# A change to a kernel

A Trainium2 kernel in raw Bass. Each change is traced through the code before it is run; then its result is given, and at the end why.

## The inputs

From the reference program:

~~~python
D_MODEL = 2048
BATCH = 1
SEQ = 256
DEPTH = 1
D_MIX = D_MODEL
SB_HEAD_DIM = 64
SB_WIDTH = D_MIX // 4
SB_HEADS = SB_WIDTH // SB_HEAD_DIM
SSM_WIDTH = D_MIX // 4
SSM_GROUP_CH = 16
SSM_GROUPS = SSM_WIDTH // SSM_GROUP_CH
SSM_STATE = 64
DIFF_WIDTH = D_MIX - SB_WIDTH - SSM_WIDTH
DIFF_HEAD_DIM = 64
DIFF_V_DIM = 2 * DIFF_HEAD_DIM
DIFF_HEADS = DIFF_WIDTH // DIFF_V_DIM
IN_COLS = 3 * SB_WIDTH + SSM_WIDTH + 3 * DIFF_WIDTH
N_GROUPS = 4
EXPERTS_PER_GROUP = 8
N_EXPERTS = N_GROUPS * EXPERTS_PER_GROUP
TOP_K_IN_GROUP = 2
D_EXPERT = D_MODEL // 4
Q_BLOCK = 128
EPS = 1e-6
kernel_name = 'hybrid_sb_s5_diffattn_hmoe'
~~~

The reference program's inputs, by name, type and shape:

~~~text
x: float32 [1, 256, 2048]
norm_mix_g: float32 [1, 2048]
w_in: float32 [1, 2048, 5120]
sb_norm_g: float32 [1, 512]
ssm_lam_re: float32 [1, 32, 64]
ssm_lam_im: float32 [1, 32, 64]
ssm_b_re: float32 [1, 32, 64, 16]
ssm_b_im: float32 [1, 32, 64, 16]
ssm_c_re: float32 [1, 32, 16, 64]
ssm_c_im: float32 [1, 32, 16, 64]
ssm_d: float32 [1, 32, 16]
ssm_log_dt: float32 [1, 32]
ssm_w_glu: float32 [1, 512, 512]
ssm_b_glu: float32 [1, 512]
ssm_norm_g: float32 [1, 512]
diff_lq1: float32 [1, 64]
diff_lk1: float32 [1, 64]
diff_lq2: float32 [1, 64]
diff_lk2: float32 [1, 64]
diff_subln_g: float32 [1, 128]
w_out: float32 [1, 2048, 2048]
norm_ffn_g: float32 [1, 2048]
router_group_w: float32 [1, 2048, 4]
router_group_b: float32 [1, 4]
router_expert_w: float32 [1, 4, 2048, 8]
router_expert_b: float32 [1, 4, 8]
expert_w1: float32 [1, 32, 2048, 512]
expert_w3: float32 [1, 32, 2048, 512]
expert_w2: float32 [1, 32, 512, 2048]
final_norm_g: float32 [2048]
~~~

## The kernel

This version passes the check below. Parts that the changes do not touch are left out, as marked.

~~~python
import concourse.bass as bass
from concourse import mybir
from contextlib import ExitStack
import math
D = 2048
T = 256
P = 128
TB = T // P
DC = D // P
SBW = D // 4
SBH = SBW // 64
SSW = D // 4
SG, SN, SC = SSW // 16, 64, 16
ST = SG * SN // P
# ... lines 15 to 24 left out
UW = 4096
SLOTS_A = 2
SLOTS_B = 6
# ... lines 28 to 32 left out
BLOCKS = ([("u", 0, 3 * SBW)] + [("sbq", 0, 0), ("sbk", 0, SBW), ("sbv", 0, 2 * SBW)]
          + [(k, i, 3 * SBW + SSW + o * (D - SBW - SSW) + 512 * i)
             for i in range(2) for o, k in enumerate(("dfq", "dfk", "dfv"))])
NB = len(BLOCKS)
OUT_UNITS = [[(8 * half + c, o) for c in range(8)] for o, half in ((0, 0), (1, 0))]
OUT_UNITS += [[(8 + c, o) for c in range(4) for o in (0, 1)], [(c, 2) for c in range(8)],
              [(12 + c, o) for c in range(4) for o in (0, 1)]]
OUT_UNITS += [[(8 * half + c, o) for c in range(8)] for o, half in ((2, 1), (3, 0), (3, 1))]
UNITS_A = 2 * NB + len(OUT_UNITS)
ROWS = 8 * UNITS_A
BUFS = 4
def rows_done(part):
# ... lines 45 to 56 stand in the diff
          rg_w, rg_b, re_w, re_b, e_w1, e_w3, e_w2, final_g, out):
    F = mybir.dt.float32
    BF = mybir.dt.bfloat16
    I32 = mybir.dt.int32
    ALU = mybir.AluOpType
    ACT = mybir.ActivationFunctionType
# ... lines 63 to 65 left out
    with ctx:
        def sb(name, shape, dt=F):
            return ctx.enter_context(nc.sbuf_tensor(name, shape, dt))
        def sem(name):
            return ctx.enter_context(nc.semaphore(name))
        ring4_at = -(-nc.sbuf_base // 32) * 32
        ring4 = sb("ring4", [P, 4 * UW])
        reg_e = sb("reg_e", [P, 2 * UW])
        reg_x = sb("reg_x", [P, TB * D])
        reg_t_at = -(-nc.sbuf_base // 32) * 32
        reg_t = sb("reg_t", [P, DC * T])
        reg_y_at = -(-nc.sbuf_base // 32) * 32
# ... lines 78 to 83 stand in the diff
        reg_s = sb("reg_s", [P, 4096])
        reg_d_at = -(-nc.sbuf_base // 32) * 32
        reg_d = sb("reg_d", [P, 8192])
        selT = nc.alloc_sbuf_tensor_at("selT", [P, T], R, offset=reg_y_at + 4 * 3584)
        y_hi_t = nc.alloc_sbuf_tensor_at("y_hi_t", [P, D], R, offset=reg_d_at + 4 * 4096)
        y_lo_t = nc.alloc_sbuf_tensor_at("y_lo_t", [P, D], R, offset=reg_d_at + 4 * 6144)
        def slot(s):
            return ring4[:, s * UW:(s + 1) * UW] if s < 4 else reg_e[:, (s - 4) * UW:(s - 3) * UW]
# ... lines 92 to 95 left out
        def unit(s):
            return slot(s).rearrange("p (c n) -> p c n", n=512)
# ... lines 98 to 151 left out
        prow = sb("prow", [DC, 4, P])
        pcol = sb("pcol", [P, 64])
        g_mix, g_ffn = pcol[:, 0:16], pcol[:, 16:32]
        g_sb, g_ssm, b_gl, d_sk = (pcol[:, 32 + 4 * i:36 + 4 * i] for i in range(4))
        g_df = pcol[:, 48:49]
        spar = reg_s[0:ST, 1024:1024 + 3 * P].rearrange("p (k n) -> p k n", n=P)
        sw = sb("sw", [P, 24, ST])
        scol = sw[:, 19:24, :]
        pw = sb("pw", [P, 4, ST])
        dt2 = sb("dt2", [ST, 2])
        ki = sb("ki", [P, ST], I32)
        crT = sb("crT", [P, 2, ST, 32])
# ... lines 164 to 167 left out
        rw = sb("rw", [P, DC, 4 + NE])
        rbias = sb("rbias", [P, 4 + NE])
        g_rows = sb("g_rows", [P, DC])
        g_slot = lamv[:, 3, 0:QE]
        psb = [ctx.enter_context(nc.psum_tensor(f"ps{i}", [P, 512], F)) for i in range(8)]
        pj, at = psb[0:4], psb[4:8]
        def out_bank(o, b):
            return (pj[b], pj[2 + b], at[2 + b], pj[b])[o]
        ring_in = [sem(f"ring_in{i}") for i in range(SLOTS_B)]
        row_hi = sem("row_hi")
        row_lo = sem("row_lo")
        row_used = sem("row_used")
# ... lines 180 to 194 left out
        b_zero = sem("b_zero")
        gchain = sem("gchain")
        vchain = sem("vchain")
        achain = sem("achain")
        xsum = sem("xsum")
        xnorm_v = sem("xnorm_v")
# ... lines 201 to 206 stand in the diff
        pT_evac = sem("pT_evac")
        sp_done = sem("sp_done")
        sp_read = sem("sp_read")
        sT_done = sem("sT_done")
        bT_done = sem("bT_done")
        bT_evac = sem("bT_evac")
# ... lines 213 to 324 left out
        def x_piece(u):
            return xt[:, u % 2, :].rearrange("p (q c) -> p c q", c=DC)[:, 8 * (u // 2):8 * (u // 2) + 8, :]
# ... lines 327 to 337 left out
        def _(sp):
            for b in range(TB):
                sp.dma_start(xt[:, b, :], x_v[:, b, :]).then_inc(x_in[b], 16)
            sp.dma_start(spar[:, 0, :], lam_re.rearrange("l (j h) n -> (l j) (h n)", h=2)).then_inc(lam_in, 16)
            sp.dma_start(spar[:, 1, :], lam_im.rearrange("l (j h) n -> (l j) (h n)", h=2)).then_inc(lam_in, 16)
            sp.dma_start(dt2[:, :], log_dt.rearrange("l (j h) -> (l j) h", h=2)).then_inc(lam_in, 16)
            sp.dma_start(prow[:, 0, :], norm_mix_g.rearrange("l (c p) -> (l c) p", p=P)).then_inc(par_in, 16)
            sp.dma_start(prow[:, 1, :], norm_ffn_g.rearrange("l (c p) -> (l c) p", p=P)).then_inc(par_in, 16)
            for i, r in enumerate((sb_norm_g, ssm_norm_g, b_glu)):
                sp.dma_start(prow[4 * i:4 * i + 4, 2, :], r.rearrange("l (c p) -> (l c) p", p=P)).then_inc(par_in, 16)
            sp.dma_start(prow[12:16, 2, :], ssm_d.rearrange("l (q g) c -> (l q) (g c)", q=4)).then_inc(par_in, 16)
            sp.dma_start(prow[0:1, 3, :], subln_g).then_inc(par_in, 16)
            def later_parameters():
                for k, (cn, c) in enumerate(((cnat, c_re), (cnat2, c_im))):
                    cv = c.rearrange("l (q g) c n -> (l g c) q n", q=4)
                    for d in range(2):
                        sp.dma_start(cn[:, :, d, :], cv).then_inc(c_in, 16)
                for i, r in enumerate((lq1, lk1, lq2, lk2)):
                    sp.dma_start(lamv[:, i, :], r.broadcast_to([P, 64])).then_inc(lq_in, 16)
                for k in range(NG):
                    sp.dma_start(rw[:, :, NG + EPG * k:NG + EPG * (k + 1)],
                                 re_w[:, k].rearrange("l (c p) e -> p (l c) e", p=P)).then_inc(rw_in, 16)
                sp.dma_start(rw[:, :, 0:NG], rg_w.rearrange("l (c p) e -> p (l c) e", p=P)).then_inc(rw_in, 16)
                sp.dma_start(g_rows[:, :], norm_ffn_g.rearrange("l (p c) -> p (l c)", p=P)).then_inc(gr_in, 16)
                sp.dma_start(rbias[:, 0:NG], rg_b.broadcast_to([P, NG])).then_inc(rw_in, 16)
                sp.dma_start(rbias[:, NG:], re_b.rearrange("l g e -> l (g e)").broadcast_to([P, NE])).then_inc(rw_in, 16)
            for n in range(UNITS_A):
                s = n % SLOTS_A
                if n < 2 * NB:
                    c0 = BLOCKS[n // 2][2]
                    src = w_in_u[:, 8 * (n % 2):8 * (n % 2) + 8, c0:c0 + 512]
                else:
# ... lines 370 to 376 stand in the diff
                if n == 12:
                    sp.wait_ge(bu_done, ST)
                    for b in range(TB):
                        sp.dma_start(xt[:, b, :], x_v[:, b, :]).then_inc(x2_in, 16)
            def item(n_, e):
                for k in range(6):
                    s = slot_of(k)
                    sp.wait_ge(slot_free, n_ * 6 + k + 1)
                    w = (w1_v, w3_v, w2_v)[k // 2]
                    src = w[:, ds(e, 1), k % 2, :, :]
                    sp.dma_start(unit(s) if k < 4 else unit2(s), src.rearrange("p e c n -> p (e c) n")).then_inc(ring_in[s], 16)
            with sp.Fori(0, NE) as e:
                item(e, e)
            sp.wait_ge(rk_ready, 2)
            extra = sp.value_load(n_extra[0:1, 0:1], min_val=0, max_val=EXTRA - 1)
            with sp.If(extra > 0):
                with sp.Fori(0, extra) as x_:
                    item(x_ + NE, sp.value_load(ids[0:1, ds(x_, 1)], min_val=0, max_val=NE - 1))
            for k in range(2 * TB):
                sp.wait_ge(f_out, k + 1)
                w = slice(D // 2 * (k % 2), D // 2 * (k % 2) + D // 2)
                sp.dma_start(out_v[:, k // 2, w], xt[:, k // 2, w]).then_inc(f_st, 16)
            sp.wait_ge(f_st, 16 * 2 * TB)
        @block.gpsimd
        def _(g):
# ... lines 402 to 406 left out
            G = nc.gpsimd
            link(G.memset(ident[:], 0.0))
            pick_ident = G.affine_select(out=ident[:, :], in_=ident[:, :], compare_op=ALU.not_equal, fill=1.0, base=0,
                                         pattern=[[-1, P]], channel_multiplier=1)
            pick_ident.then_inc(cst, 1)
            for t, val in ((ones, 1.0), (tri_neg, -1.0), (ones_neg, -1.0), (ident_b, 0.0), (ones_b, 1.0),
                           (before_b, 1.0), (mask_b, 0.0), (smask_b, 0.0), (stack2, 0.0), (rowm, 1.0), (cmask, 1.0)):
                last = G.memset(t[:], val)
            link(last)
            def pick(t, pattern, base, cm, op, fill):
                return G.affine_select(out=t, in_=t, compare_op=op, fill=fill, base=base, pattern=pattern,
# ... lines 418 to 429 left out
            link(G.iota(iota_i, [[1, SLOT]], base=0, channel_multiplier=0))
            G.tensor_copy(iota_s[:, :], iota_i).then_inc(cst, 1)
            G.memset(bnat[:, :, :, :], 0.0).then_inc(b_zero, 1)
            g.wait_ge(b_zero, 1)
            for k, b in enumerate((b_re, b_im)):
                bv = b.rearrange("l (j h) n c -> (l h) n j c", h=2)
                for h in range(2):
# ... lines 437 to 462 stand in the diff
                G.tensor_tensor(piece(hr1, u), piece(hn, u), piece(hi, u), ALU.subtract).then_inc(h_r1, 1)
            def h_low(u):
                g.wait_ge(h_mid, u + 1)
                G.tensor_tensor(piece(lo, u), piece(hr1, u), piece(mid, u), ALU.subtract).then_inc(h_lo, 1)
            for u in range(2):
                h_rest(u)
# ... lines 469 to 471 left out
        def _(a):
            A = nc.scalar
            cp = ACT.Copy
            half = D // 2
            a.wait_ge(x_in[0], 16)
            A.activation(xn[:, 0, :], xt[:, 0, :], ACT.Square, accum_out=rmsc[:, 0:1]).then_inc(xsum, 1)
            a.wait_ge(x_in[1], 16)
            A.activation(xn[:, 1, 0:half], xt[:, 1, 0:half], ACT.Square, accum_out=rmsc[:, 14:15]).then_inc(xsum, 1)
            a.wait_ge(rstd_s, 1)
            A.activation(rmsc[:, 4:6], rmsc[:, 2:4], ACT.Sqrt).then_inc(achain, 1)
            a.wait_ge(rstd_s, 2)
# ... lines 483 to 508 stand in the diff
                a.wait_ge(row_used, 16 * (n_ + 1))
                for k in range(2):
                    src = pj[2 * (n_ % 2) + k]
                    if kind == "u":
                        last = A.activation(uT[:, 2 * k:2 * k + 2, :], v3(src[:, :], T), cp)
                    elif kind in ("sbq", "dfq"):
                        q = sq if kind == "sbq" else dq
                        last = A.activation(q[:, 4 * i + 2 * k:4 * i + 2 * k + 2, :], v3(src[:, :], T), cp, scale=QSCALE)
                    elif kind == "sbk":
                        for h in range(2):
                            rows = slice(64 * h, 64 * h + 64)
                            last = A.activation(sk[rows, 4 * k + h:4 * k + h + 3:2, :], v3(src[rows, :], T), cp)
                    elif kind == "dfk":
                        for h in range(2):
                            rows = slice(64 * h, 64 * h + 64)
                            last = A.activation(dk[rows, 4 * i + 2 * k:4 * i + 2 * k + 2, h, :], v3(src[rows, :], T), cp)
                    elif kind == "sbv":
                        last = A.activation(sv[:, k, :], src[:, :], cp)
                    else:
                        last = A.activation(dv[:, k, 512 * i:512 * i + 512], src[:, :], cp)
                last.then_inc(pj_evac, 1)
            evac(0)
            for n_ in range(8):
                k, q = n_ // 4, n_ % 4
                highs(rows_done(P_BT + n_))
                a.wait_ge(bT_done, n_ + 1)
                a.wait_ge(xnorm, 2)
                a.wait_ge(xnorm_v, 2)
                for i in range(4):
# ... lines 538 to 545 stand in the diff
            for q in range(4):
                a.wait_ge(sy_evac, q + 1)
                A.activation(uT[:, q, :], uT[:, q, :], ACT.Gelu_apprx_tanh).then_inc(gelu_s, 1)
            evac(4)
            highs(rows_done(P_GLU))
            for q in range(4):
# ... lines 552 to 556 left out
            highs(rows_done(P_SB))
            a.wait_ge(nsum, 1)
            A.activation(rstd_t, at[2][:, 0:T], ACT.Sqrt, scale=1.0 / SSW, bias=lam_s[:, 6:7]).then_inc(nrt, 1)
            for hp in range(SBH // 2):
                p = P_SB + 3 * hp
                highs(rows_done(p))
                a.wait_ge(z_done, hp + 1)
                for k in range(2):
                    A.activation(sp_a[:, k, :], at[k][:, 0:384], ACT.Abs).then_inc(z_abs, 1)
                a.wait_ge(z_abs, 6 * hp + 2)
                if hp == 0:
                    a.wait_ge(nrt, 1)
                A.activation(sp_e[:, :, :], sp_a[:, :, :], ACT.Exp, scale=-1.0).then_inc(z_abs, 2)
                a.wait_ge(z_abs, 6 * hp + 4)
                A.activation(sp_a[:, :, :], sp_e[:, :, :], ACT.Ln, bias=1.0).then_inc(z_abs, 2)
                highs(rows_done(p + 2))
                a.wait_ge(z_cum, hp + 1)
                if hp:
                    a.wait_ge(sbo_done, hp)
                for k in range(2):
                    last = A.activation(sb_w[:, k, :], at[k][:, 0:384], ACT.Exp)
                last.then_inc(z_w, 1)
# ... lines 579 to 585 stand in the diff
            a.wait_ge(ny, 1)
            a.wait_ge(sbo_evac, SBH // 2)
            A.activation(nrm_sq[:, :, :], yT[:, 0:4, :], ACT.Square).then_inc(nsq, 1)
            highs(rows_done(P_SBN))
            a.wait_ge(nsum, 2)
            A.activation(rstd_t, at[3][:, 0:T], ACT.Sqrt, scale=1.0 / SBW, bias=lam_s[:, 6:7]).then_inc(nrt, 1)
# ... lines 592 to 605 left out
            def df_copy(h):
                a.wait_ge(d_pv, h + 1)
                A.activation(yT[:, 8 + h, :], at[3][:, (h % 2) * T:(h % 2) * T + T], cp).then_inc(d_y, 1)
# ... lines 609 to 611 left out
            def df_roots(k):
                a.wait_ge(nsum, 3 + k)
                a.wait_ge(ny, 2 + k)
                for i in range(2):
                    last = A.activation(df_rt[:, 512 * i:512 * i + 512], at[i][:, :], ACT.Sqrt, scale=1.0 / P, bias=lam_s[:, 6:7])
                last.then_inc(nrt, 1)
            def y_high(k):
                if k == 0:
                    a.wait_ge(row_used, 16 * NB)
                a.wait_ge(ny, (2, 1, 3, 4)[k])
                A.activation(act_hi[:, 4 * k:4 * k + 4, :], yT[:, 4 * k:4 * k + 4, :], cp).then_inc(y_hi, 1)
            for h in range(4):
                highs(rows_done(P_DF + 3 * h))
# ... lines 625 to 636 stand in the diff
            for h in range(4, DFH):
                highs(rows_out(0) + 4 * (h - 4))
                df_exp(h)
                highs(rows_out(0) + 4 * (h - 3))
                df_copy(h)
                if h == 6:
                    y_high(2)
            df_squares(1)
            highs(rows_out(2) + 2)
            df_roots(1)
            highs(rows_out(3) + 2)
            y_high(3)
            def h_squares(k):
                a.wait_ge(h_add, TB * (k + 1))
                w = slice(512 * k, 512 * k + 512)
                for b in range(TB):
                    last = A.activation(hr1[:, b, w], xt[:, b, w], ACT.Square, accum_out=fin[:, 4 * b + k:4 * b + k + 1])
                last.then_inc(h_sq, 1)
            def h_evac(n_):
                a.wait_ge(tr_done, DC // 2 + n_ + 1)
                for k in range(2):
                    c = 2 * n_ + k
                    last = A.activation(h_T[:, c, :], pj[2 + n_ % 2][:, k * T:(k + 1) * T], cp, scale=g_ffn[:, c:c + 1])
                last.then_inc(tr_evac, 1)
            highs(rows_out(5))
            h_squares(0)
            h_squares(1)
            highs(rows_out(6))
# ... lines 665 to 667 left out
            highs(rows_out(6) + 4)
            h_evac(2)
            h_evac(3)
            highs(rows_out(7))
            h_evac(4)
            h_evac(5)
            highs(rows_out(8))
# ... lines 675 to 679 left out
            def h_high(u):
                if u < 2:
                    A.activation(piece(hn, u), x_piece(u), cp, scale=rmsc[:, 10 + u % 2:11 + u % 2]).then_inc(hn_s, 1)
                A.activation(piece(hi, u), x_piece(u), cp, scale=rmsc[:, 10 + u % 2:11 + u % 2]).then_inc(h_hi, 1)
            def h_middle(u):
                a.wait_ge(h_r1 if u < 2 else h_r1_v, u % 2 + 1)
                A.activation(piece(mid, u), piece(hr1, u), cp).then_inc(h_mid, 1)
# ... lines 687 to 698 left out
            def a_up(n_):
                a.wait_ge(slot_free, used(n_, 2))
                a.wait_ge(e_hT, n_ + 1)
                A.activation(a1, psb[0][:, :], cp).then_inc(e_a1, 1)
            def a_down(i_, n_, q):
                a.wait_ge(slot_free, used(n_, 6))
                a.wait_ge(e_comb, i_ * 8 + 1)
                for k in range(4):
                    A.activation(y_hi_t[64 * q:64 * q + 64, 512 * k:512 * k + 512],
                                 psb[3 + k // 2][64 * (k % 2):64 * (k % 2) + 64, :], cp).then_inc(e_yhi, 1)
# ... lines 709 to 721 left out
            for b in range(TB):
# ... lines 723 to 730 left out
        def _(v):
# ... lines 732 to 738 left out
            def exp_rows(dst, src, k, f, t, kint):
# ... lines 740 to 742 left out
                link(V.tensor_scalar(k, t, MAGIC, -126.0, ALU.subtract, ALU.max))
# ... lines 744 to 762 left out
            for i in range(2):
                w = slice(half * i, half * i + half)
                V.tensor_scalar(xn[:, 1, w], xt[:, 1, w], rmsc[:, 7:8], None, ALU.mult).then_inc(xnorm_v, 1)
            v.wait_ge(lam_in, 16 * 3)
            V.tensor_copy(spar[:, 2, :].rearrange("p (h n) -> p h n", h=2),
                          dt2[:, :].unsqueeze(2).broadcast_to([ST, 2, 64])).then_inc(sp_done, 1)
# ... lines 769 to 780 stand in the diff
            v.wait_ge(sp_read, 1)
            R = lambda i: sw[:, i, :]
            exp_rows(R(16), R(2), R(5), R(6), R(7), ki[:, :])
            link(V.tensor_tensor(R(2), R(0), R(16), ALU.mult))
            link(V.tensor_tensor(R(3), R(1), R(16), ALU.mult))
            exp_rows(R(4), R(2), R(5), R(6), R(7), ki[:, :])
            link(V.tensor_scalar(R(5), R(3), 1.0 / (2 * math.pi), MAGIC, ALU.mult, ALU.add))
            link(V.tensor_scalar(R(5), R(5), MAGIC, None, ALU.subtract))
# ... lines 789 to 813 left out
            link(V.tensor_scalar(R(10), R(10), 1.0, None, ALU.subtract))
# ... lines 815 to 820 left out
            link(V.tensor_tensor(R(16), R(16), R(17), ALU.subtract))
# ... lines 822 to 824 left out
            fre = scol[:, 3, :].unsqueeze(2).broadcast_to([P, ST, 32])
            fim = scol[:, 4, :].unsqueeze(2).broadcast_to([P, ST, 32])
# ... lines 827 to 830 left out
            for o, (f0, f1, op, sg) in enumerate(((fre, fim, ALU.subtract, 1.0), (fim, fre, ALU.add, -1.0))):
# ... lines 832 to 842 left out
            while w_ < T:
                pr = pw[:, 0, :].unsqueeze(2).broadcast_to([P, ST, w_])
                pi = pw[:, 1, :].unsqueeze(2).broadcast_to([P, ST, w_])
                er, ei = ph[:, 0, :, 0:w_], ph[:, 1, :, 0:w_]
                t1 = reg_d[:, 0:2048].rearrange("p (j t) -> p j t", j=ST)[:, :, 0:w_]
                t2 = reg_d[:, 2048:4096].rearrange("p (j t) -> p j t", j=ST)[:, :, 0:w_]
                V.tensor_tensor(t1, er, pr, ALU.mult)
                link(V.tensor_tensor(t2, ei, pi, ALU.mult))
                link(V.tensor_tensor(ph[:, 0, :, w_:2 * w_], t1, t2, ALU.subtract))
# ... lines 852 to 855 left out
                if w_ < T:
# ... lines 857 to 859 left out
                    link(V.tensor_tensor(pw[:, 0, :], pw[:, 2, :], pw[:, 3, :], ALU.subtract))
            def ph_b(k, j):
                return ph[:, k, j, :].unsqueeze(1).broadcast_to([P, 2, T])
            def s_tile(j):
# ... lines 864 to 868 left out
                V.tensor_tensor(vv[:, 0, :], ab[:, 0, 0, :], ab[:, 1, 1, :], ALU.subtract)
# ... lines 870 to 882 left out
                V.tensor_tensor(st[:, 1, :], df[:, 0, 1, :], df[:, 1, 0, :], ALU.subtract).then_inc(s_state, 1)
# ... lines 884 to 887 left out
            for j in range(ST):
# ... lines 889 to 909 left out
            for hp in range(SBH // 2):
                v.wait_ge(z_abs, 6 * hp + 6)
                if hp:
                    v.wait_ge(z_cum, hp)
# ... lines 914 to 918 left out
            link(V.tensor_tensor(lam_s[:, 4:5], lam_s[:, 2:3], lam_s[:, 3:4], ALU.subtract))
# ... lines 920 to 934 left out
            def df_diff(h):
# ... lines 936 to 943 left out
                V.scalar_tensor_tensor(df_a[:, 0:P], df_p0[:, 0:P], ri[:, 0:1], df_t[:, 0:P], ALU.mult, ALU.subtract)
                V.scalar_tensor_tensor(df_a[:, P:3 * P], df_p1[:, 0:T], ri[:, 2:3], df_t[:, P:3 * P],
                                       ALU.mult, ALU.subtract).then_inc(d_a, 1)
# ... lines 947 to 955 left out
            def y_low(k):
                v.wait_ge(y_hi, k + 1)
                w = slice(4 * k, 4 * k + 4)
                V.tensor_tensor(act_lo[:, w, :], yT[:, w, :], act_hi[:, w, :], ALU.subtract).then_inc(y_lo, 1)
# ... lines 960 to 973 left out
            v.wait_ge(x2_in, 16 * TB)
            for k in range(4):
                v.wait_ge(row_used, rows_out((5, 5, 6, 8)[k]))
                for b in range(TB):
                    w = slice(512 * k, 512 * k + 512)
                    V.tensor_tensor(xt[:, b, w], out_bank(k, b)[:, :], xt[:, b, w], ALU.add).then_inc(h_add, 1)
            v.wait_ge(tr_done, DC)
            for k in range(2):
                c = DC - 2 + k
                last = V.tensor_scalar(h_T[:, c, :], pj[3][:, k * T:(k + 1) * T], g_ffn[:, c:c + 1], None, ALU.mult)
            last.then_inc(tr_evac, 1)
# ... lines 985 to 993 left out
            for b in range(TB):
# ... lines 995 to 997 left out
            def along(ap, w):
                return ap.broadcast_to([P, TB, w])
            def first_hit(dst, src, mx, w):
                link(V.reduce_max(mx, src, axis=AX))
                link(V.tensor_tensor(r_tp[:, :, 0:w], src, along(mx, w), ALU.is_ge))
                link(V.tensor_tensor(r_tp[:, :, 0:w], r_tp[:, :, 0:w], r_desc[:, 0:w].unsqueeze(1).broadcast_to([P, TB, w]), ALU.mult))
                link(V.reduce_max(r_mx, r_tp[:, :, 0:w], axis=AX))
                link(V.tensor_tensor(dst, r_tp[:, :, 0:w], along(r_mx, w), ALU.is_equal))
            o4 = [P, TB, NG, EPG]
# ... lines 1007 to 1010 left out
            V.tensor_tensor(r_xg[:, :, 0:NG], lg[:, :, 0:NG], along(r_gm, NG), ALU.subtract)
# ... lines 1012 to 1016 left out
            V.tensor_tensor(r_xg[:, :, NG:NG + 1], r_m2, r_m1, ALU.subtract).then_inc(rt_m, 1)
# ... lines 1018 to 1025 left out
            V.tensor_scalar(pos, pos, 1.0, None, ALU.subtract).then_inc(rk_ready, 1)
            v.wait_ge(rk_ready, 1)
            def extra_items():
# ... lines 1029 to 1032 left out
                link(V.tensor_tensor(x_c, x_e, x_n, ALU.subtract))
                V.tensor_copy(n_extra, x_e[:, NE - 1:NE])
                o8, o9 = [P, EXTRA, NE], [P, TB, EXTRA, NE]
# ... lines 1036 to 1043 left out
                link(V.tensor_scalar(x_c, x_c, 1.0, float(SLOT), ALU.subtract, ALU.mult))
                link(V.tensor_tensor(x_q[:, :, :], pos, x_c.unsqueeze(1).broadcast_to([P, TB, NE]), ALU.add))
# ... lines 1046 to 1048 left out
                V.scalar_tensor_tensor(posx[:, :, NE:], iota_s[:, 0:EXTRA].unsqueeze(1).broadcast_to([P, TB, EXTRA]), -float(SLOT),
# ... lines 1050 to 1056 left out
            gfb = g_rows[:, :].unsqueeze(2).broadcast_to([P, DC, P])
            def select_slots(i_, n0, nq):
                ob3 = [P, nq, SLOT]
                for b in range(TB):
# ... lines 1061 to 1063 left out
            def select_weights(i_, n0, nq):
                ob3 = [P, nq, SLOT]
                v.wait_ge(e_sel, i_ + 1)
                for b in range(TB):
# ... lines 1068 to 1071 left out
            def h_low(u):
                v.wait_ge(h_mid, u + 1)
                V.tensor_tensor(piece(lo, u), piece(hr1, u), piece(mid, u), ALU.subtract).then_inc(h_lo_v, 1)
            def h_rest(u):
                v.wait_ge(h_hi, u + 1)
                V.scalar_tensor_tensor(piece(hr1, u), x_piece(u), rmsc[:, 10 + u % 2:11 + u % 2], piece(hi, u),
                                       ALU.mult, ALU.subtract).then_inc(h_r1_v, 1)
# ... lines 1079 to 1109 left out
            def v_down(n_, q):
                for k in range(4):
                    v.wait_ge(e_yhi, n_ * 4 + k + 1)
                    w = slice(512 * k, 512 * k + 512)
                    last = V.tensor_tensor(y_lo_t[64 * q:64 * q + 64, w], psb[3 + k // 2][64 * (k % 2):64 * (k % 2) + 64, :],
                                           y_hi_t[64 * q:64 * q + 64, w], ALU.subtract)
# ... lines 1116 to 1161 left out
            for b in range(TB):
# ... lines 1163 to 1172 left out
        def _(pe):
            M = nc.tensor.matmul
            TR = nc.tensor.transpose
            pe.wait_ge(cst, 1)
            for m in range(DC // 2):
                if m % 4 == 0:
# ... lines 1179 to 1185 stand in the diff
                        last = TR(pj[m % 4][:, k2 * T + b * P:k2 * T + b * P + P], xn[:, b, c * P:(c + 1) * P], ident[:, :])
                last.then_inc(tr_done, 1)
                if m == 1:
                    pe.wait_ge(par_in, 16 * 7)
                    for i in range(3):
                        TR(at[0][:, 16 * i:16 * i + 16], prow[:, i, :], ident[0:16, 0:16])
# ... lines 1192 to 1204 left out
                TR(at[2 + n_ % 2][:, 0:P], bnat[:, k, 4 * q:4 * q + 4, :].rearrange("p a c -> p (a c)"), ident[:, :]).then_inc(bT_done, 1)
            def c_transpose(k):
                if k == 0:
                    pe.wait_ge(c_in, 16 * 4)
                    pe.wait_ge(pT_evac, 1)
                    pe.wait_ge(sp_read, 1)
# ... lines 1211 to 1217 stand in the diff
                return last
# ... lines 1219 to 1226 stand in the diff
                if part % 8 == 0:
# ... lines 1228 to 1239 stand in the diff
                            last = products(banks[b][:, :], [t[:, b * P:(b + 1) * P] for t in x_], w, cc == 0, cc == DC - 1)
                    else:
                        for ct in range(4):
                            last = products(banks[ct // 2][:, (ct % 2) * T:(ct % 2) * T + T], [t[:, ct * P:(ct + 1) * P] for t in w], x_,
                                            cc == 0 and ct % 2 == 0, cc == DC - 1)
                    last.then_inc(row_used, 1)
            def s_in(j):
# ... lines 1247 to 1252 left out
                for k in range(2):
                    last = M(at[j % 2][:, k * T:(k + 1) * T], bpad[:, k, j, :], uT[:, j // 4, :], start=True, stop=True)
                last.then_inc(bu_done, 1)
            def s_y(j):
# ... lines 1257 to 1261 left out
                M(o, crT[:, 0, j, :], s_s[j % 2][:, 0, :], start=True, stop=False)
                last = M(o, crT[:, 1, j, :], s_s[j % 2][:, 1, :], start=False, stop=True)
                last.then_inc(sy_used, 1)
            def glu():
                pe.wait_ge(glu_in, 16)
                pe.wait_ge(gelu_s, 4)
                for co in range(4):
                    for c in range(4):
                        last = M(at[co // 2][:, (co % 2) * T:(co % 2) * T + T], glu_w[:, c, co * P:(co + 1) * P], uT[:, c, :],
                                 start=c == 0, stop=c == 3)
                    last.then_inc(glu_done, 1)
            def sums4(n_, bank):
                pe.wait_ge(nsq, n_)
                for q in range(4):
                    last = M(bank[:, 0:T], ones[:, :], nrm_sq[:, q, :], start=q == 0, stop=q == 3)
                last.then_inc(nsum, 1)
            def sb_scores(hp):
                if hp == 0:
                    pe.wait_ge(pj_evac, 4)
                    pe.wait_ge(glu_sig, 4)
                else:
                    pe.wait_ge(z_w, hp)
                for k in range(2):
                    h = 2 * hp + k
                    z = at[k]
                    M(z[:, 0:T], sk[:, h, 0:P], sq[:, hp, :], start=True, stop=True, skip_group_check=True)
                    M(z[:, T:T + P], sk[:, h, P:T], sq[:, hp, P:T], start=False, stop=True, skip_group_check=True)
                    M(z[:, 0:P], ident_b[:, :], smask_b[:, :], start=False, stop=True, skip_group_check=True)
                    last = M(z[:, T:T + P], ident_b[:, :], smask_b[:, :], start=False, stop=True, skip_group_check=True)
                last.then_inc(z_done, 1)
            def sb_cum(hp):
                pe.wait_ge(z_sp, hp + 1)
                for k in range(2):
                    z = at[k]
                    M(z[:, 0:T], tri_neg[:, :], sp_t[:, k, 0:T], start=False, stop=True, skip_group_check=True)
                    M(z[:, P:T], ones_neg[:, :], sp_t[:, k, T:T + P], start=False, stop=True, skip_group_check=True)
                    last = M(z[:, T:T + P], tri_neg[:, :], sp_t[:, k, T:T + P], start=False, stop=True, skip_group_check=True)
                last.then_inc(z_cum, 1)
            def sb_out(hp):
                pe.wait_ge(z_w, hp + 1)
                if hp:
                    pe.wait_ge(sbo_evac, hp)
                else:
                    pe.wait_ge(nrt, 1)
                for k in range(2):
                    h = 2 * hp + k
                    o = at[2][64 * k:64 * k + 64, :]
                    M(o[:, 0:T], sv[:, 0, 64 * h:64 * h + 64], sb_w[:, k, 0:T], start=True, stop=True)
                    last = M(o[:, P:T], sv[:, 1, 64 * h:64 * h + 64], sb_w[:, k, T:T + P], start=False, stop=True, skip_group_check=True)
                last.then_inc(sbo_done, 1)
            def df_scores(h):
# ... lines 1313 to 1315 left out
                if h == 4:
                    pe.wait_ge(pj_evac, NB - 1)
# ... lines 1318 to 1320 left out
                M(at[0][:, 0:2 * P], dq[:, h, 0:P], dk[:, h, :, 0:P], start=True, stop=False)
                M(at[0][:, 0:2 * P], ident_b[:, :], mask_b[:, :, :], start=False, stop=True)
                M(at[1][:, :], dq[:, h, P:T], dk[:, h, :, :], start=True, stop=True)
                M(at[1][:, :].rearrange("p (r k) -> p r k", r=2)[:, :, P:T], ident_b[:, :], mask_b[:, :, :],
                  start=False, stop=True, skip_group_check=True).then_inc(d_sc, 1)
# ... lines 1326 to 1332 left out
            def df_out(h):
                pe.wait_ge(d_aT, h + 1)
                if h == 4:
                    pe.wait_ge(pj_evac, NB)
# ... lines 1337 to 1339 left out
                M(o, dv[:, 0, h * P:(h + 1) * P], df_aT[:, 0:T], start=True, stop=True)
                M(o[:, P:T], dv[:, 1, h * P:(h + 1) * P], df_aT[:, T:T + P], start=False, stop=True,
                  skip_group_check=True).then_inc(d_pv, 1)
            def df_sums(k):
                pe.wait_ge(nsq, 3 + k)
                pe.wait_ge(d_exp, 4 * k + 4)
                for i in range(2):
                    last = M(at[i][:, :], ones[:, :], df_sq[:, 512 * i:512 * i + 512], start=True, stop=True)
                last.then_inc(nsum, 1)
            steps = [[] for _i in range(8 * NB)]
# ... lines 1350 to 1353 left out
            for k in range(ST + 2):
                if k < ST:
                    steps[S_STEP[k]].append((s_in, k))
                if k >= 2:
                    steps[S_STEP[k]].append((s_y, k - 2))
            steps[P_GLU].append((glu,))
            steps[P_SB].append((sums4, 1, at[2]))
            for hp in range(SBH // 2):
                p = P_SB + 3 * hp
                steps[p].append((sb_scores, hp))
                steps[p + 2].append((sb_cum, hp))
                steps[p + 3].append((sb_out, hp))
            steps[P_SBN].append((sums4, 2, at[3]))
            for h in range(4):
                p = P_DF + 3 * h
# ... lines 1369 to 1372 left out
            for part in range(8 * NB):
# ... lines 1374 to 1376 left out
            def out_rows(n_, which=range(8)):
                for i in which:
                    cc, o = OUT_UNITS[n_][i]
                    if cc == 0:
                        pe.wait_ge(*((pj_evac, NB - 1), (pj_evac, NB), (d_y, DFH), (h_add, 2))[o])
                    w = next_row()
                    pe.wait_ge(y_lo, cc // 4 + 1)
                    if n_ >= len(OUT_UNITS) - SLOTS_A and i == 7:
                        pe.sem_inc(slot_free, 1)
                    for b in range(TB):
                        last = products(out_bank(o, b)[:, :], [t[:, cc, b * P:(b + 1) * P] for t in (act_hi, act_lo)], w,
                                        cc == 0, cc == DC - 1)
                    last.then_inc(row_used, 1)
# ... lines 1390 to 1397 left out
            df_sums(1)
            out_rows(2, range(2, 8))
            out_rows(3)
            pe.wait_ge(ny, 4)
            pe.sem_inc(slot_free, 2)
            def h_transpose(k):
# ... lines 1404 to 1417 stand in the diff
                    for b in range(TB):
                        last = M(at[0][:, 36 * b:36 * b + 36], h_T[:, c, b * P:(b + 1) * P], rw[:, c, :],
                                 start=c == 0 and b == 0, stop=c == DC - 1, skip_group_check=True)
                if k == 3:
                    last.then_inc(rt_done, 1)
            out_rows(4)
# ... lines 1424 to 1432 left out
            pe.wait_ge(row_used, ROWS)
# ... lines 1434 to 1438 left out
            M(at[1][:, 0:NE], before_b[:, :], selb[:, 0, :], start=True, stop=True)
            M(at[1][:, NE:2 * NE], before_b[:, :], selb[:, 1, :], start=True, stop=False)
            M(at[1][:, NE:2 * NE], ones_b[:, :], selb[:, 0, :], start=False, stop=True)
            M(at[2][:, 0:NE], ones_b[:, :], selb[:, 0, :], start=True, stop=False)
            M(at[2][:, 0:NE], ones_b[:, :], selb[:, 1, :], start=False, stop=True).then_inc(rk_done, 1)
            pe.sem_inc(e_hT, 1)
            pe.sem_inc(e_comb, 1)
            def landed(n_, k):
                s = slot_of(k)
                base = 16 * (UNITS_A // SLOTS_A) if s < SLOTS_A else 0
                pe.wait_ge(ring_in[s], n_ * 16 + base + 16)
                return s
            def gather(i_, ns, first=False):
                pe.wait_ge(e_sel, i_ + 1)
                for c in range(DC):
# ... lines 1454 to 1460 left out
                    for part in (hi, mid, lo):
                        for b in range(TB):
                            last = M(psb[bank][:, (c % 4) * P:(c % 4) * P + ns], part[:, b, c * P:(c + 1) * P],
# ... lines 1464 to 1467 left out
            def gates(i_, nq):
                pe.wait_ge(e_selw, i_ + 1)
                for q in range(nq):
                    for b in range(TB):
                        for k in range(2):
                            last = M(psb[7][64 * k:64 * k + 64, q:q + 1], selW[:, b, q, :], ones[:, 0:1],
                                     start=b == 0 and q == 0, stop=b == 1, skip_group_check=True)
                last.then_inc(e_gs, 1)
            def up(n_, q, m, halves):
                for half in halves:
                    s = landed(n_, 2 * m + half)
                    for c in range(8):
                        cc = 8 * half + c
                        i = c % 2
                        last = M(psb[m][64 * i:64 * i + 64, :], xeT[:, cc, 64 * q:64 * q + 64], unit(s)[:, c, :],
                                 start=cc < 2, stop=cc >= DC - 2)
                    last.then_inc(slot_free, 1)
            def turn(n_):
                for m, (ready, src) in enumerate(((e_a1, a1), (e_a3, a3))):
                    pe.wait_ge(ready, n_ + 1)
                    for f in range(EC):
                        last = M(psb[2][:, 256 * m + 64 * f:256 * m + 64 * f + 64], src[:, f * P:(f + 1) * P], stack2[:, :],
                                 start=True, stop=True)
                last.then_inc(e_hT, 1)
            def down(n_):
                pe.wait_ge(e_h, n_ + 2)
                for half in range(2):
                    s = landed(n_, 4 + half)
                    for f in range(2):
                        for i in range(4):
                            last = M(psb[3 + i // 2][64 * (i % 2):64 * (i % 2) + 64, :], hT[:, 2 * half + f, :],
# ... lines 1499 to 1501 left out
            def combine(i_, ks):
                for k in ks:
# ... lines 1504 to 1507 left out
                    M(psb[6 + k % 2][:, :], selT[:, b * P:b * P + P], y_hi_t[:, w], start=True, stop=False)
                    M(psb[6 + k % 2][:, :], selT[:, b * P:b * P + P], y_lo_t[:, w], start=False, stop=True).then_inc(e_comb, 1)
            def slots_to_rows(i_):
                pe.wait_ge(e_gev, i_ * 4 + 4)
                for b in range(TB):
                    last = M(psb[5][:, b * P:b * P + P], selS[:, b, :, :].rearrange("p q s -> p (q s)"), ident_b[:, :],
# ... lines 1514 to 1583 left out
~~~

## The check

Each version is built for the chip and then run in the instruction-level simulator with its race detector on. The run must end, and the outputs must be finite and agree with the reference within bounds. A version can fail by a data race, a semaphore race, a deadlock, NaN or inf, wrong values, a read of memory that it has not written, or a refusal by the build. The simulator fills memory that was never written with NaN and refuses most reads of bytes that still belong to an earlier tile. The race detector takes semaphore waits and drains, with what follows from them, as order. Queue order serves between TensorE's matmuls and transposes, except in the row-tile case below; on another engine it does not order a compute instruction's write after an earlier compute instruction's read, whatever the distance. It also counts as data races, when nothing orders them, two engines on one PSUM bank and 32-partition quadrant, reads included; two matmuls from different row tiles of one tiling mode into one bank and quadrant; and two Pool instructions in which different Q7 cores both read or both write the same 16 partitions, the cores being counted from each operand's start partition. A wait on an engine's compute instruction covers its earlier compute instructions. Most reads of SBUF or PSUM bytes last written under another tensor's name are refused, padding included.

## Change 1, to the kernel above

~~~diff
--- before.py
+++ after.py
@@ -45,12 +45,14 @@
     return 2 * (part + 1)
 def rows_out(n):
     return 8 * (2 * NB + n)
+NAT = 5
+R0 = 16 * NAT
 P_BT = 8
-S_STEP = [20 + 3 * k // 2 for k in range(ST + 2)]
-P_GLU = S_STEP[-1] + 3
+S_STEP = [16 + 5 * k // 4 for k in range(ST + 2)]
+P_GLU = S_STEP[-1] + 4
 P_SB = P_GLU + 2
 P_SBN = P_SB + 3 * (SBH // 2) + 1
-P_DF = P_SBN + 1
+P_DF = P_SBN + 2
 P_DFN = P_DF + 14
 def build(nc, x, norm_mix_g, w_in, sb_norm_g, lam_re, lam_im, b_re, b_im, c_re, c_im, ssm_d, log_dt,
           w_glu, b_glu, ssm_norm_g, lq1, lk1, lq2, lk2, subln_g, w_out, norm_ffn_g,
@@ -78,6 +80,7 @@
         reg_y = sb("reg_y", [P, DC * T])
         R = mybir.dt.float32r
         act_hi = nc.alloc_sbuf_tensor_at("act_hi", [P, DC, T], R, offset=reg_t_at)
+        act_x = ring4[:, 2 * UW:3 * UW].rearrange("p (c t) -> p c t", t=T)
         act_lo = nc.alloc_sbuf_tensor_at("act_lo", [P, DC, T], R, offset=ring4_at + 4 * 2 * UW)
         w_hi = nc.alloc_sbuf_tensor_at("w_hi", [P, BUFS, 512], R, offset=ring4_at + 4 * 3 * UW)
         w_lo = nc.alloc_sbuf_tensor_at("w_lo", [P, BUFS, 512], R, offset=ring4_at + 4 * (3 * UW + BUFS * 512))
@@ -201,6 +204,8 @@
         tr_evac_v = sem("tr_evac_v")
         xnorm = sem("xnorm")
         rstd_s = sem("rstd_s")
+        x_hi = sem("x_hi")
+        x_lo = sem("x_lo")
         tr_done = sem("tr_done")
         tr_evac = sem("tr_evac")
         pT_done = sem("pT_done")
@@ -370,7 +375,10 @@
                     (c0, o), (c1, o1) = OUT_UNITS[n - 2 * NB][0], OUT_UNITS[n - 2 * NB][-1]
                     src = w_out_u[:, c0:c1 + 1, 512 * o:512 * o1 + 512]
                 if n >= SLOTS_A:
-                    sp.wait_ge(row_lo, 8 * (n - SLOTS_A + 1))
+                    if 8 * (n - SLOTS_A + 1) <= R0:
+                        sp.wait_ge(row_used, 8 * (n - SLOTS_A + 1))
+                    else:
+                        sp.wait_ge(row_lo, 8 * (n - SLOTS_A + 1) - R0)
                 sp.dma_start(slot(s).rearrange("p (c n) -> p c n", n=src.shape[-1]), src).then_inc(ring_in[s], 16)
                 if n == 1:
                     later_parameters()
@@ -437,26 +445,32 @@
                     g.dma_start(bnat[64 * h:64 * h + 64, k, :, 16 * h:16 * h + 16], bv[h]).then_inc(b_in, 16)
             G.memset(ph[:, 0, :, 0:1], 1.0)
             G.memset(ph[:, 1, :, 0:1], 0.0).then_inc(k_zero, 1)
-            row = [0]
+            row = [R0]
             def lows(done):
                 while row[0] < min(done + BUFS, ROWS):
                     i = row[0]
                     u, c = i // 8, i % 8
-                    g.wait_ge(row_hi, i + 1)
+                    g.wait_ge(row_hi, i - R0 + 1)
                     G.tensor_tensor(w_lo[:, i % BUFS, :], unit(u % SLOTS_A)[:, c, :], w_hi[:, i % BUFS, :], ALU.subtract).then_inc(row_lo, 1)
                     row[0] += 1
-                g.wait_ge(row_lo, row[0])
-            lows(rows_done(7))
+                g.wait_ge(row_lo, row[0] - R0)
+            def x_low(chunks):
+                for c in chunks:
+                    g.wait_ge(row_used, R0 - DC + c + 1)
+                    G.tensor_tensor(act_lo[:, c, :], act_x[:, c, :], act_hi[:, c, :], ALU.subtract).then_inc(x_lo, 1)
             g.wait_ge(k_zero, 1)
             g.wait_ge(cT_done, 2)
             link(G.memset(sk[64:128, 0:8:2, :], 0.0))
             G.memset(sk[0:64, 1:8:2, :], 0.0).then_inc(dk_zero, 1)
             g.wait_ge(dk_zero, 1)
-            lows(rows_done(S_STEP[-1]))
             g.wait_ge(sy_used, ST)
             link(G.memset(dk[64:128, :, 0, :], 0.0))
             G.memset(dk[0:64, :, 1, :], 0.0).then_inc(dk_zero, 1)
             g.wait_ge(dk_zero, 2)
+            g.wait_ge(x_hi, 1)
+            x_low(range(0, 12))
+            lows(R0)
+            x_low(range(12, DC))
             lows(ROWS)
             def h_rest(u):
                 g.wait_ge(h_hi, u + 1)
@@ -483,26 +497,24 @@
             for i in range(2):
                 w = slice(half * i, half * i + half)
                 A.activation(xn[:, 0, w], xt[:, 0, w], cp, scale=rmsc[:, 6:7]).then_inc(xnorm, 1)
-            row = [0]
+            row = [R0]
             def highs(done):
                 while row[0] < min(done + BUFS, ROWS):
                     i = row[0]
                     u, c = i // 8, i % 8
                     if c == 0:
                         a.wait_ge(ring_in[u % SLOTS_A], 16 * (u // SLOTS_A + 1))
-                    if i >= BUFS:
+                    if i - R0 >= BUFS:
                         a.wait_ge(row_used, i - BUFS + 1)
                     A.activation(w_hi[:, i % BUFS, :], unit(u % SLOTS_A)[:, c, :], cp).then_inc(row_hi, 1)
                     row[0] += 1
             a.wait_ge(pT_evac, 1)
-            for n_ in range(DC // 2):
+            for n_ in range(0, DC // 2, 2):
                 a.wait_ge(tr_done, n_ + 1)
                 for k in range(2):
                     c = 2 * n_ + k
-                    last = A.activation(act_hi[:, c, :], pj[n_ % 4][:, k * T:(k + 1) * T], cp, scale=g_mix[:, c:c + 1])
+                    last = A.activation(act_x[:, c, :], pj[n_ % 4][:, k * T:(k + 1) * T], cp, scale=g_mix[:, c:c + 1])
                 last.then_inc(tr_evac, 1)
-                if n_ >= 4:
-                    highs(n_ - 3 - BUFS)
             def evac(n_):
                 kind, i, _c = BLOCKS[n_]
                 highs(16 * (n_ + 1))
@@ -538,8 +550,14 @@
                     last = A.activation(bpad[:, k, 4 * q + i, :], at[2 + n_ % 2][:, 0:P], cp, scale=rowm[:, i:i + 1])
                 last.then_inc(bT_evac, 1)
             a.wait_ge(dk_zero, 1)
-            for n_ in (1, 2, 3):
-                evac(n_)
+            evac(1)
+            a.wait_ge(tr_evac_v, DC // 4)
+            a.wait_ge(tr_evac, DC // 4)
+            for k in range(4):
+                last = A.activation(act_hi[:, 4 * k:4 * k + 4, :], act_x[:, 4 * k:4 * k + 4, :], cp)
+            last.then_inc(x_hi, 1)
+            evac(2)
+            evac(3)
             highs(rows_done(S_STEP[-1]))
             a.wait_ge(s_state, ST)
             a.dma_start(glu_w[:, :, :], w_glu.rearrange("l (c p) n -> p (l c) n", p=P)).then_inc(glu_in, 16)
@@ -579,7 +597,7 @@
                 highs(rows_done(p + 3))
                 a.wait_ge(sbo_done, hp + 1)
                 A.activation(yT[:, hp, :], at[2][:, 0:T], cp).then_inc(sbo_evac, 1)
-                if hp == 0:
+                if hp == 1:
                     a.wait_ge(dk_zero, 2)
                     evac(5)
             evac(6)
@@ -625,12 +643,13 @@
                 df_exp(h)
                 highs(rows_done(P_DF + 3 * h + 3))
                 df_copy(h)
-                if h == 1:
+                if h == 2:
                     evac(7)
             df_squares(0)
             evac(8)
             highs(rows_done(P_DFN))
             df_roots(0)
+            highs(16 * NB)
             y_high(0)
             evac(9)
             y_high(1)
@@ -769,12 +788,11 @@
             v.wait_ge(pT_done, 1)
             V.tensor_copy(pcol[:, 0:49], at[0][:, 0:49]).then_inc(pT_evac, 1)
             v.wait_ge(pT_evac, 1)
-            for n_ in range(DC // 2):
-                v.wait_ge(tr_evac, n_ + 1)
+            for n_ in range(1, DC // 2, 2):
+                v.wait_ge(tr_done, n_ + 1)
                 for k in range(2):
                     c = 2 * n_ + k
-                    last = V.scalar_tensor_tensor(act_lo[:, c, :], pj[n_ % 4][:, k * T:(k + 1) * T], g_mix[:, c:c + 1],
-                                                  act_hi[:, c, :], ALU.mult, ALU.subtract)
+                    last = V.tensor_scalar(act_x[:, c, :], pj[n_ % 4][:, k * T:(k + 1) * T], g_mix[:, c:c + 1], None, ALU.mult)
                 last.then_inc(tr_evac_v, 1)
             v.wait_ge(sT_done, 1)
             V.tensor_copy(sw[:, 0:3, :], at[1][:, 0:3 * ST].rearrange("p (k j) -> p k j", j=ST)).then_inc(sp_read, 1)
@@ -1179,7 +1197,7 @@
                     pe.wait_ge(xnorm, m // 4 + 1)
                     pe.wait_ge(xnorm_v, m // 4 + 1)
                 if m >= 4:
-                    pe.wait_ge(tr_evac_v, m - 3)
+                    pe.wait_ge(tr_evac if m % 2 == 0 else tr_evac_v, (m - 4) // 2 + 1)
                 for k2 in range(2):
                     for b in range(TB):
                         c = 2 * m + k2
@@ -1211,7 +1229,7 @@
                 for q in range(4):
                     last = TR(at[k][:, P * q:P * q + P], (cnat, cnat2)[k][:, q, :, :].rearrange("p d n -> p (d n)"), ident[:, :])
                 last.then_inc(cT_done, 1)
-            row = [0]
+            row = [R0]
             def products(out, lhs, rhs, first, last_):
                 for i, (p, q) in enumerate(((0, 0), (0, 1), (1, 0))):
                     last = M(out, lhs[p], rhs[q], start=first and i == 0, stop=last_ and i == 2, skip_group_check=True)
@@ -1219,8 +1237,24 @@
             def next_row():
                 i = row[0]
                 row[0] += 1
-                pe.wait_ge(row_lo, i + 1)
+                pe.wait_ge(row_lo, i - R0 + 1)
                 return w_hi[:, i % BUFS, :], w_lo[:, i % BUFS, :]
+            def native_row(n_, cc, banks):
+                u = 2 * n_ + cc // 8
+                if cc % 8 == 0:
+                    pe.wait_ge(ring_in[u % SLOTS_A], 16 * (u // SLOTS_A + 1))
+                if n_ == 0:
+                    pe.wait_ge(tr_evac if cc // 2 % 2 == 0 else tr_evac_v, cc // 4 + 1)
+                w = unit(u % SLOTS_A)[:, cc % 8, :]
+                if BLOCKS[n_][0] == "sbv":
+                    for b in range(TB):
+                        last = M(banks[b][:, :], act_x[:, cc, b * P:(b + 1) * P], w, start=cc == 0, stop=cc == DC - 1,
+                                 skip_group_check=True)
+                else:
+                    for ct in range(4):
+                        last = M(banks[ct // 2][:, (ct % 2) * T:(ct % 2) * T + T], w[:, ct * P:(ct + 1) * P], act_x[:, cc, :],
+                                 start=cc == 0 and ct % 2 == 0, stop=cc == DC - 1, skip_group_check=True)
+                return last
             def project(part):
                 n_ = part // 8
                 kind = BLOCKS[n_][0]
@@ -1228,12 +1262,16 @@
                     if n_ >= 2:
                         pe.wait_ge(pj_evac, n_ - 1)
                     elif n_ == 0:
-                        pe.wait_ge(tr_evac_v, DC // 2 - 2)
+                        pe.wait_ge(tr_evac, 3)
+                        pe.wait_ge(tr_evac_v, 3)
                 banks = pj[2 * (n_ % 2):2 * (n_ % 2) + 2]
                 for cc in (2 * (part % 8), 2 * (part % 8) + 1):
+                    if n_ < NAT:
+                        native_row(n_, cc, banks).then_inc(row_used, 1)
+                        continue
                     w = next_row()
-                    if n_ == 0:
-                        pe.wait_ge(tr_evac_v, cc // 2 + 1)
+                    if n_ == NAT:
+                        pe.wait_ge(x_lo, cc + 1)
                     x_ = act_hi[:, cc, :], act_lo[:, cc, :]
                     if kind in ("sbv", "dfv"):
                         for b in range(TB):
@@ -1404,14 +1442,14 @@
                 pe.wait_ge(h_add, TB * (k + 1))
                 for m in (2 * k, 2 * k + 1):
                     if m >= 2:
-                        pe.wait_ge(tr_evac, DC // 2 + m - 1)
+                        pe.wait_ge(tr_evac, DC // 4 + m - 1)
                     for k2 in range(2):
                         for b in range(TB):
                             c = 2 * m + k2
                             last = TR(pj[2 + m % 2][:, k2 * T + b * P:k2 * T + b * P + P], xt[:, b, c * P:(c + 1) * P], ident[:, :])
                     last.then_inc(tr_done, 1)
             def h_logits(k):
-                pe.wait_ge(tr_evac, DC // 2 + 2 * k + 2)
+                pe.wait_ge(tr_evac, DC // 4 + 2 * k + 2)
                 if k == 0:
                     pe.wait_ge(rw_in, 16 * 7)
                 for c in range(4 * k, 4 * k + 4):
~~~

### Trace

1. Hunks in order.
   - Constants: `NAT = 5`, `R0 = 80`. `S_STEP` runs 16..37 (ST = 16), giving `P_GLU` = 41, `P_SB` = 43, `P_SBN` = 56, `P_DF` = 58, `P_DFN` = 72.
   - `act_x`: a view of `ring4` slot 2, on the bytes of `act_lo` (16·256·4 B = one unit).
   - Semaphores `x_hi`, `x_lo`.
   - SP: ring waits move to `row_used`, then to `row_lo` minus R0.
   - Pool: `lows` starts at 80; new `x_low`; two early `lows` calls go.
   - ACT: `highs` starts at 80; evacuates even transpose pairs; new `act_hi` copies; evac(5) and evac(7) move; `highs(16 * NB)` is added.
   - V: evacuates odd pairs.
   - PE: transpose waits, `native_row`, `project`, and the later `tr_evac` constants.

2. Transposes. PE at m=4 waits `tr_evac` 1 (pair 0, pj[0]); m=5 waits `tr_evac_v` 1; m=6 and m=7 wait 2. ACT takes n_=0,2,4,6 on banks 0 and 2, V takes 1,3,5,7 on banks 1 and 3, each behind `tr_done` n_+1. No bank is shared by the two engines. V lost its `tr_evac` waits, but its last trip waits `tr_done` 8, so PE's reads of `xn` still precede V's later work. `g_mix` is read after `pT_evac` on both engines.

3. Does block 0 overwrite an unread bank? Part 0 waits 3 and 3, so pairs 4 and 5 (pj[0], pj[1]) are out. Pairs 6 and 7 (pj[2], pj[3]) are covered before block 1, because chunks 12..15 of block 0 wait value 4 on both semaphores. The chunk waits match the producers: cc=0 waits `tr_evac` 1, cc=2 `tr_evac_v` 1, cc=14 `tr_evac_v` 4.

4. `native_row` legality. Both operands are fp32 SBUF, the moving width is 256 or 512 columns, and the output is one bank. For ct=1 `start` is false at cc=0. The Trainium skill's PSUM page says a first_mm clears the bits over the whole bank, so the second half finds clear bits and overwrites, then accumulates. That is right, since ct=0 is issued first.

5. Ring. For n=2..11 SP waits `row_used` 8(n-1): n=2 waits 8, n=11 waits 80, so PE's reads of the old unit are complete. For n=12 it waits `row_lo` 8, which is row 87, the last of unit 10; Pool waited for `row_hi` of that row, so ACT's read is covered too. n=27 waits `row_lo` 128, row 207, the last of unit 25. PE waits `ring_in` at cc=0 and 8, ACT at c=0 from unit 10. One load per slot semaphore is in flight.

6. The aliased bytes. ACT copies `act_x` to `act_hi` after `tr_evac` 4 and `tr_evac_v` 4, so all writes are visible. Pool waits `x_hi` 1, then for chunk c `g.wait_ge(row_used, R0 - DC + c + 1)`: 65 for c=0, 80 for c=15. Row 64+c is block 4's read of that chunk, the last native read. Pool then writes `act_lo[:, c, :]` over the same element addresses it reads. Is a byte read under a stale name? Each `act_x` chunk was last written through `ring4` until its own `x_low`; PE reads `act_lo` chunk cc only after `x_lo` cc+1, in block 5. Blocks 6 onward follow on PE. `act_hi` is covered through Pool's `x_hi` wait.

7. Could Pool, ACT and PE lock at row 80? PE part 40 needs `pj_evac` 4 (evac(3)), `row_lo` 1 and `x_lo` 1. Pool needs `sy_used` 16 (step 37), `x_hi` (after evac(1)), `row_used` 65..76, then `row_hi` 1..4. ACT makes these in `highs(80)` inside evac(4), before its `row_used` 80 wait and after gelu. Gelu needs `sy_evac` 4, whose products s_y(15) stand at step 37, ahead of part 40. `x_low(12..15)` then needs 77..80, all native rows. No cycle.

8. Earlier ACT waits. evac(0) needs row 16; part 16 needs `pj_evac` 1; part 24 needs evac(1), which needs `dk_zero` 1 and so `cT_done` 2. The steps of `c_transpose` are left out. It writes at[0] and at[1], and s_in(0) now writes at[0] at step 16 instead of 20; whether the transposes stand earlier, and s_in's own waits, cannot be seen.

9. w_hi reuse: row 84 waits `row_used` 81, so PE has finished row 80; PE waited `row_lo`, so Pool's read is finished as well. Rows 80..83 need no wait, as nothing used the buffers before.

10. Look-ahead against the later steps.
   - Glu: `highs(84)` reaches row 87, waiting `row_used` 84, which part 41 gives.
   - hp=0: p=43, `highs(92)` waits part 45, where sb_cum stands.
   - hp=1 ends at part 49; evac(5) needs row 96 (part 47); PE needs `pj_evac` 6 only at part 56.
   - hp=3 ends at part 55; evac(6) needs 112, which is part 55. Part 64 needs it.
   - h=2 ends near part 67; evac(7) needs 128 (part 63), before part 72 needs it.
   - h=3 ends at part 70; evac(8) calls `highs(144)`, up to row 147, waiting part 71.

11. Is `y_high(0)` stranded? `P_DFN` 72 feeds rows only to 149, while `y_high(0)` waits `row_used` 160. The added `highs(16 * NB)` feeds to 163, row 163 waiting 160. Unit 20 loads on `row_lo` 72, row 151. Parts 73..79 need only `pj_evac` 8. It proceeds.

12. SP at n=12 waits `bu_done` 16 after issuing unit 12's load: s_in(15) is at step 34, and unit 13, the next load, is needed by PE at part 52. The xt reload still stands after row 87 as before.

13. Later counts: first-phase `tr_evac` now ends at DC//4 = 4, and `h_transpose` and `h_logits` use 4 as base. `tr_done` still counts 8, so `DC // 2 + n_ + 1` and `DC` hold. Left-out users of `tr_evac` cannot be checked.

14. Removed `lows` calls: Pool's sk clear stays behind `cT_done` 2, and the dk clear behind `sy_used` 16; PE's s_y products there follow V's states. No printed access loses its order.

15. Weighing: no printed line fails. The riskiest new access is Pool's in-place `act_lo` write over `act_x`, closed by the `row_used` wait and `x_hi`. The residual doubt is the unseen placement of `c_transpose` beside the earlier s_in. The forecast is a pass.

Verdict before the run: it passes the check (chance of passing: 77 in 100).

### Result

The version passed the check. It also gave the right result on a Trainium2 chip.

## Why change 1 passed

A near version failed with a data race:

~~~text
PsumBankConflict: PSUM bank conflict (core 0): DVE READ(ps0) and the earlier Activation READ(ps0) both use PSUM bank 0, partitions 0-31, and nothing orders them: the earlier instruction is Activation instruction #6 and engine DVE is only synchronized with Activation instructions through #4.
Prior Instruction I-683 : ACT Activation wait:S[tr_done]>=1 out=[dt.float32@ring4_set+8192:[[16384, 128], [1, 256]]] in=[dt.float32@ps0_set:[[512, 128], [1, 256]], 0, dt.float32@pcol_set:[[64, 128], [1, 1]], 0] func=ActivationFunctionType.Copy  update:S[tr_evac]++1
[cut]
~~~

From that version to this one (the hunks that bear on the fault; 7 others are left out):

~~~diff
--- before.py
+++ after.py
@@ -510,8 +510,10 @@
                     row[0] += 1
             a.wait_ge(pT_evac, 1)
-            for n_ in range(DC // 2):
+            for n_ in range(0, DC // 2, 2):
                 a.wait_ge(tr_done, n_ + 1)
-                c = 2 * n_
-                A.activation(act_x[:, c, :], pj[n_ % 4][:, 0:T], cp, scale=g_mix[:, c:c + 1]).then_inc(tr_evac, 1)
+                for k in range(2):
+                    c = 2 * n_ + k
+                    last = A.activation(act_x[:, c, :], pj[n_ % 4][:, k * T:(k + 1) * T], cp, scale=g_mix[:, c:c + 1])
+                last.then_inc(tr_evac, 1)
             def evac(n_):
                 kind, i, _c = BLOCKS[n_]
@@ -786,8 +789,10 @@
             V.tensor_copy(pcol[:, 0:49], at[0][:, 0:49]).then_inc(pT_evac, 1)
             v.wait_ge(pT_evac, 1)
-            for n_ in range(DC // 2):
+            for n_ in range(1, DC // 2, 2):
                 v.wait_ge(tr_done, n_ + 1)
-                c = 2 * n_ + 1
-                V.tensor_scalar(act_x[:, c, :], pj[n_ % 4][:, T:2 * T], g_mix[:, c:c + 1], None, ALU.mult).then_inc(tr_evac_v, 1)
+                for k in range(2):
+                    c = 2 * n_ + k
+                    last = V.tensor_scalar(act_x[:, c, :], pj[n_ % 4][:, k * T:(k + 1) * T], g_mix[:, c:c + 1], None, ALU.mult)
+                last.then_inc(tr_evac_v, 1)
             v.wait_ge(sT_done, 1)
             V.tensor_copy(sw[:, 0:3, :], at[1][:, 0:3 * ST].rearrange("p (k j) -> p k j", j=ST)).then_inc(sp_read, 1)
~~~

The easiest place to break is the evacuation of the transposes. V used to follow ACT through `v.wait_ge(tr_evac, n_ + 1)`. This change drops that wait, and both engines now wait only on `tr_done`, which orders neither against the other.

What keeps them apart is the split by pair. ACT runs `range(0, DC // 2, 2)` and V runs `range(1, DC // 2, 2)`, each reading `pj[n_ % 4]`. ACT therefore reads pj[0] and pj[2], and V reads pj[1] and pj[3].

The near version split each pair by halves instead. ACT read `pj[n_ % 4][:, 0:T]` and V read `pj[n_ % 4][:, T:2 * T]`, both behind `tr_done` n_+1. The message names an ACT read of ps0 behind tr_done>=1, 256 columns into ring4, which is the n_ = 0 copy. The DVE instruction is cut off; likely it is V's read of the other half.

The rule comes from the message and the check: two engines on one bank and quadrant, reads included. The Trainium skill's PSUM page agrees, and reports that ScalarE and VectorE reads collide even on disjoint columns.

Later owners are ordered through PE. Part 0 waits 3 on both semaphores, and the chunk waits of block 0 reach 4 on both before block 1 takes pj[2] and pj[3].

The trace in hindsight. The forecast was right. Step 2 decided it: "No bank is shared by the two engines"; step 3 closed the reuse by PE.

Step 11 is false in "Parts 73..79 need only `pj_evac` 8": `next_row` also makes them wait `row_lo`, 67 to 80 for rows 146 to 159, and rows 150 to 159 come from the added `highs(16 * NB)`. Its conclusion stands.

Steps 8 and 13 left open the place of `c_transpose`, the waits of `s_in` and unseen users of `tr_evac`. The result settles these for this version: no race and no hang in the simulator, and a right result on the chip.

To carry over. When PSUM evacuation is shared between ScalarE and VectorE and their mutual wait is removed, check that they divide by bank (or quadrant) and not by columns of one bank, since two unordered reads already conflict. Then recount each wait on the split semaphores.
